# A change to a kernel

A Trainium2 kernel in Tile. Each change is traced through the code before it is run; then its result is given, and at the end why.

## The inputs

From the reference program:

~~~python
D_MODEL = 1024
BATCH = 1
SEQ = 256
DEPTH = 1
CHUNK = 64
Q_BLOCK = 128
MEM_LEN = 256
EPS = 1e-6
DA_HEADS = 4
DA_QK_DIM = D_MODEL // 16
DA_V_DIM = 2 * DA_QK_DIM
DA_QK_COLS = DA_HEADS * 2 * DA_QK_DIM
DA_WIDTH = DA_HEADS * DA_V_DIM
GLA_HEADS = 4
GLA_K_DIM = D_MODEL // 16
GLA_V_DIM = D_MODEL // 8
GLA_QK_COLS = GLA_HEADS * GLA_K_DIM
GLA_WIDTH = GLA_HEADS * GLA_V_DIM
GLA_GATE_RANK = 16
GLA_TAU = 16.0
MIX_WIDTH = DA_WIDTH + GLA_WIDTH
IN_WIDTH = 2 * DA_QK_COLS + DA_WIDTH + 2 * GLA_QK_COLS + 2 * GLA_WIDTH + GLA_GATE_RANK
CROSS_HEADS = 4
CROSS_DIM = D_MODEL // CROSS_HEADS
N_GROUPS = 4
EXPERTS_PER_GROUP = 8
N_EXPERTS = N_GROUPS * EXPERTS_PER_GROUP
TOP_K = 2
D_EXPERT = D_MODEL // 2
EXPERT_BLOCK = 128
HEAD_DIM = 64
MOBA_HEADS = 8
MOBA_BLOCK = 256
MOBA_TOPK = 3
MOBA_Q_CHUNK = 8
DSA_HEADS = 8
DSA_TOPK = 256
DSA_Q_CHUNK = 16
IDX_HEADS = 8
IDX_DIM = 64
X_HEADS = 4
X_HEAD_DIM = 128
ROPE_THETA = 10000.0
RMS_EPS = 1e-6
N_BRANCH = 3
NEG_INF = -jnp.inf
def setup_inputs(seed=0):
    out = dict(first_inputs(seed))
    for name, value in second_inputs(seed + 1).items():
        if name != "x":
            out[name + "_2"] = value
    return out
def setup_inputs(seed=0):
    import zlib
    import numpy as np
    out = dict(_drawn_inputs(seed))
    spreads = {}
    factors = {'da_q_norm': 3.73,
     'lambda_k2': 5.096,
     'da_out_norm': 2.812,
     'gla_gate_b': 3.104,
     'gla_out_norm': 3.799,
     'norm_cross': 8.0,
     'norm_mem': 8.0,
     'cross_q_norm': 8.0,
     'cross_k_norm': 6.621,
     'b_group': 8.0,
     'b_expert': 4.527,
     'g_in_2': 7.54,
     'b_merge_2': 8.0,
     'g_mem_2': 8.0,
     'g_final_2': 2.67}
    for name, (base, spread) in spreads.items():
        noise = np.random.default_rng([zlib.crc32(name.encode()), seed]).standard_normal(out[name].shape)
        drawn = base * np.exp(spread * noise) if base else spread * noise
        out[name] = __import__('jax').numpy.asarray(drawn.astype(out[name].dtype))
    for name, factor in factors.items():
        out[name] = (out[name] * factor).astype(out[name].dtype)
    return out
~~~

## The kernel

This version passes the check below. Parts that the changes do not touch are left out, as marked.

~~~python
from contextlib import ExitStack, nullcontext
import numpy as np
import concourse.bass as bass
import concourse.tile as tile
from concourse import mybir
from concourse._compat import with_exitstack
F32 = mybir.dt.float32
F32R = mybir.dt.float32r
BF = mybir.dt.bfloat16
I32 = mybir.dt.int32
U8 = mybir.dt.uint8
OP = mybir.AluOpType
AF = mybir.ActivationFunctionType
AX = mybir.AxisListType
P = 128
T = 256
D = 1024
PSUM = bass.MemoryType.PSUM
NEG = -1e30
LAM_INIT = 0.8 - 0.6
PRIO = 400
V_MIX, V_CROSS, V_MEM, V_FFN, V_IN2, V_MEM2, V_MERGE = 0, 8, 16, 24, 32, 40, 48
V_DAQ, V_DAK, V_DAO, V_GLAO, V_CQ, V_CK = 72, 73, 74, 75, 76, 78
NVEC = 80
C_ID, C_U, C_IOTA, C_ROW, C_ONE, C_COS, C_SIN, C_CAUS = 0, 128, 256, 320, 321, 449, 577, 705
NCST = 961
M_TRI, M_BLK, M_MSK, M_PAIR = 0, 384, 640, 896
NMX = 898
def shape_constants():
# ... lines 30 to 32 left out
    same = (i[:, None] // 64) == (i[None, :] // 64)
    L = (same & (i[:, None] <= i[None, :])).astype(np.float32)
# ... lines 35 to 58 left out
def tile_layers(ctx: ExitStack, tc: tile.TileContext, A, out, dbg=None, upto=99):
    nc = tc.nc
    V, S, PE, G, SP = nc.vector, nc.scalar, nc.tensor, nc.gpsimd, nc.sync
    R1, R2, R3, UT, K2A, K2B = 5, 6, 1, 8, 26, 31
    REUSE = dict(reuse_waits="tile")
    const = ctx.enter_context(tc.tile_pool(name="const", bufs=1))
    small = ctx.enter_context(tc.tile_pool(name="small", bufs=4))
    ring1 = ctx.enter_context(tc.tile_pool(name="ring1", bufs=1))
    utp = ctx.enter_context(tc.tile_pool(name="utp", bufs=1))
    wspf = ctx.enter_context(tc.tile_pool(name="wspf", bufs=1))
    pmm = ctx.enter_context(tc.tile_pool(name="pmm", bufs=4, space=PSUM))
    psm = ctx.enter_context(tc.tile_pool(name="psm", bufs=4, space=PSUM))
    st = {"ring2": None, "n": 0, "floor": 10 ** 9}
    ORDER = "222222uuuu11111uuu3u"
    def unit(dt=F32):
        if st["ring2"] is None:
            return ring1.tile([P, 2048], dt, tag="w1", name="w1", bufs=R1)
        r = ORDER[st["n"] % len(ORDER)]
        st["n"] += 1
        if r == "u":
            return ut((P, 2048), dt)
        if r == "1":
            return ring1.tile([P, 2048], dt, tag="w1", name="w1", bufs=R1)
        if r == "2":
            return st["ring2"].tile([P, 2048], dt, tag="w2", name="w2", bufs=R2)
        return st["ring3"].tile([P, 2048], dt, tag="w3", name="w3", bufs=R3)
    def mmp(shape=(P, 512)):
        return pmm.tile(list(shape), F32, tag="mm", name="mm")
    def smp(shape=(P, 512)):
        return psm.tile(list(shape), F32, tag="sm", name="sm")
    def tiny(n, dt=F32):
        return small.tile([P, n], dt, tag=f"t{n}", name=f"t{n}", bufs=8 if n < 32 else 3)
    def k2(shape=(P, 512), dt=F32):
        return st["k2"].tile(list(shape), dt, tag="k2", name="k2")
    def ut(shape=(P, 2048), dt=F32, name="ut"):
        return utp.tile(list(shape), dt, tag="ut", name=name, bufs=UT)
    def dump(name, ap):
        if dbg is not None and name in dbg:
            SP.dma_start(dbg[name], ap)
    def open_layer(n, k2n, wn):
        st["wsp"] = tc.alloc_tile_pool(name="wsp" + n, bufs=wn, **REUSE)
        st["k2"] = tc.alloc_tile_pool(name="k2" + n, bufs=k2n, **REUSE)
    def close_layer():
        for k in ("k2", "wsp"):
            st[k].release()
    def w_units(W, c0, n, k0, nd, dmas=1):
        us = []
        for k in range(k0, k0 + nd, 4):
            u = unit()
            v = u[:, :4 * n].rearrange("p (d n) -> p d n", d=4)
            c = 4 // dmas
            for i in range(0, 4, c):
                SP.dma_start(v[:, i:i + c], W[(k + i) * P:(k + i + c) * P, c0:c0 + n].rearrange("(d p) n -> p d n", p=P))
            us.append(v)
        return us
    h = const.tile([P, 2, D], F32, name="h")
    cst = const.tile([P, NCST], F32, name="cst")
# ... lines 116 to 120 left out
        for tt in range(2):
            SP.dma_start(h[:, tt, b * 512:(b + 1) * 512], A["x"][tt * P:(tt + 1) * P, b * 512:(b + 1) * 512])
        us += w_units(A["w_in"], 0, 512, 4 * b, 4, 2)
    mx = tc.alloc_tile_pool(name="mx", bufs=1, **REUSE)
    vec_r = mx.tile([NVEC, P], F32, name="vec_r")
# ... lines 126 to 128 left out
    cstm = mx.tile([P, NMX], F32, name="cstm")
    wgr = mx.tile([P, 128], F32, name="wgr")
    gw = mx.tile([16, 256], F32, name="gw")
    gb = mx.tile([P, 256], F32, name="gb")
    wrt = mx.tile([P, 320], F32, name="wrt")
    brt = const.tile([P, 40], F32, name="brt")
    lamv = mx.tile([P, 4, 64], F32, name="lamv")
    ident = cst[:, C_ID:C_ID + P]
    tri = cstm[:, M_TRI:M_TRI + 384]
    ones = cst[:, C_ONE:C_ONE + P]
    iota = cst[:, C_IOTA:C_IOTA + 32]
    iota1 = cst[:, C_IOTA + 32:C_IOTA + 64]
    U = cst[:, C_U:C_U + P]
    vec = const.tile([P, NVEC], F32, name="vec")
# ... lines 143 to 145 left out
    hb = const.tile([P, 26], F32, name="hb")
# ... lines 147 to 149 left out
    junk_a = const.tile([P, 512], BF, name="junk_a")
    def col(i):
        return vec[:, i:i + 1]
# ... lines 153 to 170 left out
    def rsqrt2(x):
        y, q = tiny(2), tiny(2)
        V.tensor_scalar(y.bitcast(I32), x.bitcast(I32), -0.5, float(0x5f3759df), op0=OP.mult, op1=OP.add)
        for f in (3.0, 12.0, 768.0):
            for c in range(2):
                s = slice(c, c + 1)
                V.scalar_tensor_tensor(q[:, s], y[:, s], y[:, s], x[:, s], op0=OP.mult, op1=OP.mult)
            for c in range(2):
                s = slice(c, c + 1)
                V.scalar_tensor_tensor(y[:, s], q[:, s], f, y[:, s], op0=OP.subtract, op1=OP.mult)
        return y
    def row_ms(src):
        p = tiny(4)
        for b in range(2):
            S.activation(junk_a, src(0, b), AF.Square, scale=1 / 32, accum_out=p[:, 2 * b:2 * b + 1])
            V.scalar_tensor_tensor(junk_a, src(1, b), 1 / 1024, src(1, b), op0=OP.mult, op1=OP.mult,
                                   accum_out=p[:, 2 * b + 1:2 * b + 2])
        return p
    def row_stats(p):
        ss, ev = tiny(2), tiny(2)
        V.scalar_tensor_tensor(ss, p[:, 0:2], 1e-6, p[:, 2:4], op0=OP.add, op1=OP.add)
        G.tensor_scalar(ev, ss, 1e-6, None, op0=OP.mult)
        return rsqrt(ss, 1.0, 2, 0.0), ev
    def rows4(t=None):
        if t is not None:
            return lambda tt, b: t[:, tt, b * 512:(b + 1) * 512]
        ts = [[k2() for _ in range(2)] for _ in range(2)]
        return lambda tt, b: ts[tt][b]
    def load_rows(src):
        r = rows4()
        for tt in range(2):
            for b in range(2):
                SP.dma_start(r(tt, b), src[tt * P:(tt + 1) * P, b * 512:(b + 1) * 512])
        return r
    hss = {}
    def residual(ps, blk):
        for tt in range(2):
            hs = h[:, tt, blk * 512:(blk + 1) * 512]
            V.tensor_tensor(hs, ps[tt], hs, op=OP.add)
        if blk == 0:
            hss["p"] = tiny(4)
        for tt in range(2):
            S.activation(junk_a[:, :512], h[:, tt, blk * 512:(blk + 1) * 512], AF.Square, scale=1 / 32,
                         accum_out=hss["p"][:, 2 * blk + tt:2 * blk + tt + 1])
    def h_rs():
        ss = tiny(2)
        V.scalar_tensor_tensor(ss, hss["p"][:, 0:2], 1e-6, hss["p"][:, 2:4], op0=OP.add, op1=OP.add)
        return rsqrt2(ss)
    def scaled(xn, src, rs):
        for b in range(2):
            V.tensor_scalar(xn(0, b), src(0, b), rs[:, 0:1], None, op0=OP.mult)
            S.activation(xn(1, b), src(1, b), AF.Copy, scale=rs[:, 1:2])
        return xn
    def evac_split(hi, lo, ps, g=None):
        if g is None:
            S.activation(hi, ps, AF.Copy)
            V.tensor_tensor(lo, ps, hi.bitcast(F32), op=OP.subtract)
        else:
            st["ev"] = (S.activation(hi, ps, AF.Copy, scale=g),
                        V.scalar_tensor_tensor(lo, ps, g, hi.bitcast(F32), op0=OP.mult, op1=OP.subtract))
    def ut_pair():
        return ut((P, 8, T), F32R, "uh"), ut((P, 8, T), F32R, "ul")
    def feature_major(xn, v0, pair=None, qs=range(4)):
        uh, ul = pair or ut_pair()
        for q in qs:
            ps = smp((P, 2, T))
            for tt in range(2):
                for dd in range(2):
                    d = 2 * q + dd
                    PE.transpose(ps[:, dd, tt * P:(tt + 1) * P], xn(tt, d // 4)[:, d % 4 * P:(d % 4 + 1) * P], ident)
            for dd in range(2):
                d = 2 * q + dd
                evac_split(uh[:, d], ul[:, d], ps[:, dd], col(v0 + d))
        return uh, ul
    hsrc = rows4(h)
    def w_split(src, fill):
        d, n = src.shape[1:]
        if fill:
            wh = wspf.tile([P, d * n], F32R, tag="whf", name="whf", bufs=2)
            wl = wspf.tile([P, d * n], F32R, tag="wlf", name="wlf", bufs=2)
        else:
            wh = st["wsp"].tile([P, d * n], F32R, tag="whm", name="whm")
            wl = st["wsp"].tile([P, d * n], F32R, tag="wlm", name="wlm")
        wh = wh.rearrange("p (d n) -> p d n", d=d)
        wl = wl.rearrange("p (d n) -> p d n", d=d)
        with tc.high_priority(offset=0 if fill else max(0, min(PRIO, tc.cur_priority - st["floor"]))):
# ... lines 257 to 266 left out
        at = 0
# ... lines 268 to 290 left out
        def __init__(self, uT, W, c0, form):
            self.a, self.form, self.ps, self.k = (uT, W, c0), form, None, 0
            self.us = w_units(W, c0, 512, 0, 8)
        def run(self, n=8):
            n = min(n, 8 - self.k)
            self.ps = gemm(*self.a, 512, self.form, fill=1, ps=self.ps, part=(self.k, n), us=self.us)
            self.k += n
    def gemm_res(uT, W, then=None, halves=(0, 1)):
        ps = [None, None]
        for half in halves:
            for blk in range(2):
                ps[blk] = gemm(uT, W, blk * 512, 512, "A", ps=ps[blk], part=(4 * half, 4),
                               ends=(4 * halves[0], 4 * halves[1] + 3))
        for blk in range(2):
            residual(ps[blk], blk)
            if then:
                then(blk)
    W_IN = A["w_in"]
# ... lines 309 to 318 left out
    msk = mx.tile([P, 256], U8, name="msk")
# ... lines 320 to 326 left out
    grT = mx.tile([16, T], F32, name="grT")
    V.tensor_copy(grT, gps[:16, :T])
    zps = smp((P, 2, 256))
    for tt in range(2):
        PE.matmul(zps[:, tt], grT[:, tt * P:(tt + 1) * P], gw, start=True, stop=True)
    z, az = k2((P, 2, 256)), k2((P, 2, 256))
    for tt in range(2):
        V.scalar_tensor_tensor(z[:, tt], zps[:, tt], rs1[:, tt:tt + 1], gb, op0=OP.mult, op1=OP.add)
    V.scalar_tensor_tensor(az, z, -1.0, z, op0=OP.mult, op1=OP.max)
    S.activation(az, az, AF.Exp, scale=-1.0)
    S.activation(az, az, AF.Ln, bias=1.0)
    la = k2((P, 2, 256))
    V.scalar_tensor_tensor(la, z, 0.0, az, op0=OP.min, op1=OP.subtract)
# ... lines 340 to 344 left out
        V.tensor_scalar(dqT[f], dqps[f], col(V_DAQ), None, op0=OP.mult)
# ... lines 346 to 354 left out
    for tt in range(2):
# ... lines 356 to 361 left out
    V.tensor_scalar(sc_q, rq, 0.125, None, op0=OP.mult)
    V.tensor_scalar(ns_q, rq, -0.125, None, op0=OP.mult)
    Ex = ut((P, 4, 2, T), name="Ex")
    for tt in range(2):
# ... lines 366 to 375 left out
        for tt in range(2):
            V.tensor_tensor(kn_[tt], dkps[tt].rearrange("p (a b) -> p a b", a=8),
                            rk[:, 8 * tt:8 * tt + 8, None].to_broadcast([P, 8, 64]), op=OP.mult)
    Ub, ones_b = const.tile([P, P], BF, name="Ub"), const.tile([P, P], BF, name="ones_b")
# ... lines 380 to 385 left out
    def mem_T():
        mT.extend(feature_major(memx, V_MEM))
        mst.extend(row_stats(row_ms(memx)))
# ... lines 389 to 392 left out
    def mem_gemm(i, n=8):
        if i not in mf:
            mf[i] = Filler(mT, A["w_ckv"], i * 512, "A")
        mf[i].run(n)
    def mem_keys(blk):
        ps = mf[blk].ps
        ss4 = tiny(4)
        mkn[blk] = kn_ = [k2((P, 2, 256)) for _ in range(2)]
        for tt in range(2):
            S.activation(kn_[tt].rearrange("p a b -> p (a b)"), ps[tt], AF.Copy)
        for tt in range(2):
            for hh in range(2):
                S.activation(junk_a[:, :256], kn_[tt][:, hh], AF.Square, accum_out=ss4[:, 2 * tt + hh:2 * tt + hh + 1])
        rk = rsqrt(ss4, 1.0 / 256, 4, mst[1])
        for tt in range(2):
            G.tensor_tensor(kn_[tt], kn_[tt], rk[:, 2 * tt:2 * tt + 2, None].to_broadcast([P, 2, 256]), op=OP.mult)
    def mem_keys_T(blk):
        kn_ = mkn[blk]
        for hh in range(2):
            pt = smp((P, 2, T))
            for tt in range(2):
                for cc in range(2):
                    PE.transpose(pt[:, cc, tt * P:(tt + 1) * P], kn_[tt][:, hh, cc * P:(cc + 1) * P],
                                 ident)
            for cc in range(2):
                S.activation(kT[2 * blk + hh][:, cc], pt[:, cc], AF.Copy, scale=col(V_CK + cc))
    def mem_values(blk):
        ps = mf[2 + blk].ps
        if blk == 0:
            vvs.append(ut((P, 4, 512), name="vv"))
        for tt in range(2):
            S.activation(vvs[0][:, 2 * tt + blk], ps[tt], AF.Copy, scale=mst[0][:, tt:tt + 1])
    dkT = []
    for tt in range(2):
# ... lines 427 to 430 left out
        S.activation(x, ps, AF.Copy, scale=col(V_DAK))
        dkT.append(x)
    R1t = mx.tile([P, T], F32, name="R1t")
    ps = smp((P, 2, P))
    for tt in range(2):
# ... lines 436 to 439 left out
    lt = mx.tile([P, 64], F32, name="lt")
# ... lines 441 to 445 left out
    nlam = const.tile([P, 1], F32, name="nlam")
# ... lines 447 to 485 left out
    def diff_pT(tt):
        pT = []
        for kt in range(tt + 1):
            ps = smp((P, 4, P))
            for hd in range(4):
                PE.transpose(ps[:, hd], smt[tt][hd][0][:, kt * P:(kt + 1) * P], ident)
            p = k2((P, 4, P))
            S.activation(p, ps, AF.Copy)
            pT.append(p)
        pTd.append(pT)
# ... lines 496 to 500 left out
    V.scalar_tensor_tensor(gq, qps[0], 0.125, Rb, op0=OP.mult, op1=OP.mult)
    V.tensor_tensor(gk, qps[1], Rb, op=OP.mult)
    for o, x, e in ((qp, gq, e_pos), (qn, gq, e_neg), (qr, gq, e_run), (kn, gk, e_neg), (kp, gk, e_pos), (kd, gk, e_end)):
        V.tensor_tensor(o, x, e, op=OP.mult)
    gv = [k2() for _ in range(2)]
    vps2 = gemm(u1, W_IN, 2048, 512, "A")
    for tt in range(2):
        S.activation(gv[tt], vps2[tt], AF.Copy, scale=rs1[:, tt:tt + 1])
    diff_scores(1)
    aT = [k2((P, 4, P)) for _ in range(2)]
    for tt in range(2):
# ... lines 512 to 514 left out
        for hp in range(2):
            for w, (kk, qq) in enumerate(((kn, qp), (kp, qn))):
                for r in range(2):
                    rs_ = slice(64 * r, 64 * r + 64)
                    PE.matmul(pss[r][:, w, hp], kk[rs_, hp, tsl], qq[rs_, hp, tsl], start=True, stop=True)
        for r in range(2):
            for w in range(2):
                V.copy_predicated(aT[tt][:, r::2], msk[:, None, w * P:(w + 1) * P].to_broadcast([P, 2, P]), pss[r][:, w])
    kdT = k2((P, 2, 2, P))
    for tt in range(2):
        ps = smp((P, 2, P))
        for f in range(2):
            PE.transpose(ps[:, f], kd[:, f, tt * P:(tt + 1) * P], ident)
        S.activation(kdT[:, tt], ps, AF.Copy)
    mem_T()
    dv = [k2() for _ in range(2)]
    dps = gemm(u1, W_IN, 1024, 512, "A")
    for tt in range(2):
        S.activation(dv[tt], dps[tt], AF.Copy, scale=rs1[:, tt:tt + 1])
    diff_pT(0)
    state = [None]
    for c in range(3):
        rs_ = slice(64 * (c % 2), 64 * (c % 2) + 64)
        ps = smp((P, 2, P))
        for hp in range(2):
            for r in range(2):
                PE.matmul(ps[64 * r:64 * r + 64, hp], kdT[rs_, c // 2, hp, 64 * r:64 * r + 64],
                          gv[c // 2][rs_, (2 * hp + r) * P:(2 * hp + r + 1) * P], start=True, stop=True)
        s = k2((P, 2, P))
        if c == 0:
# ... lines 545 to 554 left out
    for tt in range(2):
        o = k2((P, 4, P))
        pss = [smp((P, 2, P)) for _ in range(2)]
        for hp in range(2):
            for r in range(2):
                hd = 2 * hp + r
                PE.matmul(pss[r][:, hp], aT[tt][:, hd], gv[tt][:, hd * P:(hd + 1) * P], start=True, stop=True)
            for cc in range(2):
                c = 2 * tt + cc
                for r in range(2) if c else ():
                    rs_ = slice(64 * r, 64 * r + 64)
                    PE.matmul(pss[r][64 * cc:64 * cc + 64, hp], qr[rs_, hp, c * 64:c * 64 + 64], state[c][rs_, hp],
                              start=False, stop=True, skip_group_check=True)
        for r in range(2):
            V.tensor_copy(o[:, r::2], pss[r])
# ... lines 570 to 583 left out
    for tt in range(2):
# ... lines 585 to 588 left out
        for hd in range(4):
            S.activation(junk_a[:, :P], ps[:, hd], AF.Square, scale=r8s[tt][:, hd, 0:1],
                         accum_out=ss4[:, 4 * tt + hd:4 * tt + hd + 1])
        dps4.append(ps)
    gt = []
    for tt in range(2):
        t = k2()
        S.activation(t, gps2[tt], AF.Tanh, scale=hr1[:, tt:tt + 1])
        V.scalar_tensor_tensor(t, t, 1.0, gps2[tt], op0=OP.add, op1=OP.mult)
        gt.append(t)
    for tt in range(2):
# ... lines 600 to 606 left out
    for tt in range(2):
# ... lines 608 to 615 left out
    def cat(b, src, g, tt):
        ps = smp((P, 4, P))
        for hd in range(4):
            PE.transpose(ps[:, hd], src[:, hd], ident)
        sl = (slice(None), slice(4 * b, 4 * b + 4), slice(tt * P, (tt + 1) * P))
        evac_split(ch[sl], cl[sl], ps, g)
    ch, cl = ut_pair()
    for tt in range(2):
        cat(1, og[tt], hb[:, 25:26], tt)
    for tt in range(2):
        cat(0, da[tt], hb[:, 24:25], tt)
    uc = []
    def uc_half(b):
        uc[:] = feature_major(hsrc, V_CROSS, uc or None, range(2 * b, 2 * b + 2))
    gemm_res((ch, cl), A["w_o"], uc_half, (1, 0))
    dump("h1", h)
# ... lines 632 to 651 left out
    for hd in range(4):
        for tt in range(2):
            PE.matmul(rq_ps[:, tt, hd:hd + 1], sq[hd][:, tt * P:(tt + 1) * P], ones[:, :1], start=True, stop=True)
    rq = rsqrt(rq_ps.rearrange("p a b -> p (a b)"), 1.0 / 256, 8, evc)
    sc_q, ns_q = tiny(8), tiny(8)
# ... lines 657 to 662 left out
    for hp in range(2):
        for tt in range(2):
# ... lines 665 to 673 left out
            for hh in range(2):
                j = 2 * hp + hh
                S.activation(e[:, hh], ps[:, hh], AF.Exp, bias=nb[:, hh:hh + 1],
                             scale=sc_q[:, 4 * tt + j:4 * tt + j + 1], accum_out=s2[:, hh:hh + 1])
            V.reciprocal(r2, s2)
            for hh in range(2):
# ... lines 680 to 684 left out
    for hd in range(4):
        ps = smp((P, 2, T))
        for tt in range(2):
            for mt in range(2):
                PE.transpose(ps[:, mt, tt * P:(tt + 1) * P], pt_in[hd][tt][:, mt * P:(mt + 1) * P], ident)
        p = wspf.tile([P, 2, T], F32, tag="whf", name="p", bufs=2)
        S.activation(p, ps, AF.Copy)
        ps = smp((P, 2, T))
        for dc in range(2):
# ... lines 694 to 699 left out
    lps = []
    def by_chunk(t):
        v = t.rearrange("p t (b f k) -> p t b k f", b=2, k=4)
        return lambda tt, d: v[:, tt, d // 4, d % 4]
    def rows_T(xfT, x, b):
        for q in range(2 * b, 2 * b + 2):
            ps = smp((P, 2, T))
            for tt in range(2):
                for dd in range(2):
                    d = 2 * q + dd
                    PE.transpose(ps[:, dd, tt * P:(tt + 1) * P], x(tt, d), ident)
            S.activation(xfT[:, 2 * q], ps[:, 0], AF.Copy, scale=col(V_FFN + 2 * q))
            V.tensor_scalar(xfT[:, 2 * q + 1], ps[:, 1], col(V_FFN + 2 * q + 1), None, op0=OP.mult)
    def logits(b):
        rows_T(xfT, by_chunk(h), b)
        if b == 0:
            lps.append(smp((P, 2, 40)))
        for d in range(4 * b, 4 * b + 4):
            for tt in range(2):
                PE.matmul(lps[0][:, tt], xfT[:, d, tt * P:(tt + 1) * P], wrt[:, d * 40:(d + 1) * 40], start=d + tt == 0,
                          stop=d == 7, skip_group_check=True)
    gemm_res((oh, ol), A["w_co"], logits)
    dump("h2", h)
    close_layer()
    mx.release()
    if upto <= 2:
        return
    moeb = tc.alloc_tile_pool(name="moeb", bufs=1, **REUSE)
    st["ring3"] = tc.alloc_tile_pool(name="ring3", bufs=1, **REUSE)
    st["ring2"] = tc.alloc_tile_pool(name="ring2", bufs=1, **REUSE)
    def mt(shape, name, dt=F32):
        return moeb.tile([P] + list(shape), dt, name=name)
    def bc(ap, n):
        return ap[:, :, None].to_broadcast([P, 2, n])
    xnt = mt([2, D], "xn")
    rs = row_stats(hss["p"])[0]
    for b in range(2):
        for tt in range(2):
            S.activation(rows4(xnt)(tt, b), hsrc(tt, b), AF.Copy, scale=rs[:, tt:tt + 1])
    xn = by_chunk(xnt)
    lg = mt([2, 40], "lg")
    for tt in range(2):
        V.scalar_tensor_tensor(lg[:, tt], lps[0][:, tt], rs[:, tt:tt + 1], brt, op0=OP.mult, op1=OP.add)
    vals, vale = mt([2, 8], "vals"), mt([2, 8], "vale")
    G.memset(vals, 3e38)
    G.memset(vale, 3e38)
    pen, mle, ml2 = mt([2, 8], "pen"), mt([2, 32], "mle"), mt([2, 32], "ml2")
    V.tensor_reduce(vals[:, :, 0:1], lg[:, :, :4], axis=AX.X, op=OP.max)
    for tt in range(2):
        V.match_replace(pen[:, tt], vals[:, tt], lg[:, tt, :8], 1e37)
    V.tensor_scalar(pen, pen, 1e36, NEG, op0=OP.is_lt, op1=OP.mult)
    V.tensor_tensor(mle.rearrange("p a (g e) -> p a g e", g=4), lg[:, :, 8:].rearrange("p a (g e) -> p a g e", g=4),
                    pen[:, :, :4, None].to_broadcast([P, 2, 4, 8]), op=OP.add)
    top = mt([2, 8], "top")
    for tt in range(2):
        V.max(top[:, tt], mle[:, tt])
    V.tensor_copy(vale[:, :, :2], top[:, :, :2])
    for tt in range(2):
        V.match_replace(ml2[:, tt], vale[:, tt], mle[:, tt], 1e37)
    M = mt([2, 32], "M", BF)
    V.tensor_scalar(M, ml2, 1e36, None, op0=OP.is_gt)
    pps = smp((P, 2, 32))
    PE.matmul(pps[:, 0], Ub, M[:, 0], start=True, stop=True)
    PE.matmul(pps[:, 1], ones_b, M[:, 0], start=True, stop=False)
    PE.matmul(pps[:, 1], Ub, M[:, 1], start=False, stop=True)
    pos, over = mt([2, 32], "pos"), mt([2, 32], "over")
    V.scalar_tensor_tensor(pos, pps, 1.0, M, op0=OP.add, op1=OP.mult)
    sel = {}
    def gather(q, half):
        if half == 0:
            Dm = moeb.tile([P, 2, 4, 32], F32, tag="Dm", name="Dm", bufs=2)
            for tt in range(2):
                V.tensor_tensor(Dm[:, tt], iota1[:, None, :].to_broadcast([P, 4, 32]),
                                pos[:, tt, 4 * q:4 * q + 4, None].to_broadcast([P, 4, 32]), op=OP.is_equal)
            sel[q] = (Dm, moeb.tile([P, 8, P], F32, tag="xg", name="xg", bufs=2))
        Dm, xg = sel[q]
        ps = smp((P, 4, P))
        for dd in range(4):
            for tt in range(2):
                PE.matmul(ps[:, dd], xn(tt, 4 * half + dd), Dm[:, tt].rearrange("p e s -> p (e s)"),
                          start=tt == 0, stop=tt == 1)
        for dd in range(4):
            d = 4 * half + dd
            if dd % 2:
                S.activation(xg[:, d], ps[:, dd], AF.Copy, scale=col(V_FFN + d))
            else:
                V.tensor_scalar(xg[:, d], ps[:, dd], col(V_FFN + d), None, op0=OP.mult)
    gather(0, 0)
    eg, se, pg = mt([2, 4], "eg"), mt([2], "se"), mt([2], "pg")
    V.tensor_tensor(eg, lg[:, :, :4], vals[:, :, 0:1].to_broadcast([P, 2, 4]), op=OP.subtract)
    S.activation(eg, eg, AF.Exp)
    V.tensor_reduce(se, eg, axis=AX.X, op=OP.add)
    gate, den = mt([2, 32], "gate"), mt([2], "den")
    V.tensor_tensor(gate, mle, vale[:, :, 0:1].to_broadcast([P, 2, 32]), op=OP.subtract)
    S.activation(gate, gate, AF.Exp)
    V.tensor_tensor(gate, gate, M, op=OP.mult)
    V.tensor_reduce(den, gate, axis=AX.X, op=OP.add)
    V.tensor_tensor(den, den, se, op=OP.mult)
    V.reciprocal(pg, den)
    V.tensor_tensor(gate, gate, bc(pg, 32), op=OP.mult)
    V.tensor_scalar(over, pos, 32.5, None, op0=OP.is_gt)
    V.tensor_tensor(over, over, gate, op=OP.mult)
    cps = smp((P, 64))
    for tt in range(2):
        PE.matmul(cps[:32, 0:1], M[:, tt], ones_b[:, :1], start=tt == 0, stop=tt == 1)
    flag = moeb.tile([32, 1], F32, name="flag")
    V.tensor_scalar(flag, cps[:32, 0:1], 32.5, None, op0=OP.is_gt)
    cps = smp((P, 64))
    PE.matmul(cps[:32, 0:1], U[:32, :32], flag, start=True, stop=True)
    ohr = moeb.tile([32, 32], F32, name="ohr")
    V.tensor_scalar(ohr, iota[:32], cps[:32, 0:1], flag, op0=OP.is_equal, op1=OP.mult)
    cps = smp((P, 64))
    PE.matmul(cps[:1, :32], cst[:32, C_ROW:C_ROW + 1], ohr, start=True, stop=True)
    PE.matmul(cps[:1, 32:33], flag, ones[:32, :1], start=True, stop=True)
    lst = moeb.tile([1, 33], I32, name="lst")
    V.tensor_copy(lst, cps[:1, :33])
    loads, loaded = [], []
    def chained():
        return tc.issue_after(st["dma"].ins) if 0 < len(loaded) < len(ORDER) else nullcontext()
    def add_gu(q, k):
        def go(g, j):
            u = unit().rearrange("p (d n) -> p d n", d=4)
            with chained():
                st["dma"] = SP.dma_start(u, A[g][4 * q + j, 4 * k * P:(4 * k + 4) * P, :].rearrange("(p d) n -> p d n", p=P))
            return [u]
        loads.extend([lambda g=g, j=j: go(g, j) for g in ("w_e_gate", "w_e_up") for j in range(4)])
    def add_dn(q, k, fine):
        W = A["w_e_down"]
        def go(j):
            u = unit().rearrange("p (c n) -> p c n", c=2)
            with chained():
                st["dma"] = SP.dma_start(u, W[4 * q + j, 2 * k * P:2 * (k + 1) * P, :].rearrange("(p c) n -> p c n", p=P))
            return [u]
        def go_fine():
            us = [unit().rearrange("p (c n) -> p c n", c=2) for _ in range(4)]
            for cc in range(2):
                for b in range(2):
                    for j in range(4):
                        SP.dma_start(us[j][:, cc, b * 512:(b + 1) * 512],
                                     W[4 * q + j, 2 * k * P:2 * (k + 1) * P, b * 512:(b + 1) * 512]
                                     .rearrange("(p c) n -> p c n", p=P)[:, cc])
            return us
        loads.extend([go_fine] if fine else [lambda j=j: go(j) for j in range(4)])
    for q in range(8):
        for k in range(2):
            add_gu(q, k)
        for k in range(2):
            add_dn(q, k, fine=q == 7 and k == 1)
    def fetch(n):
        while len(loaded) < n:
            loaded.extend(loads.pop(0)())
    def weights(n):
        st["i"] += n
        fetch(st["i"])
        return loaded[st["i"] - n:st["i"]]
    st["i"] = 0
    fetch(len(ORDER))
    def silu_mul(o, gp, up, t):
        S.activation(t, gp, AF.Tanh, scale=0.5)
        V.scalar_tensor_tensor(t, t, 1.0, gp, op0=OP.add, op1=OP.mult)
        V.scalar_tensor_tensor(o, t, 0.5, up, op0=OP.mult, op1=OP.mult)
    def experts(q):
        Dm, xg = sel[q]
        gp, up = mmp(), mmp()
        for k in range(2):
            for g, ps in enumerate((gp, up)):
                us = weights(4)
                for dd in range(4):
                    d = 4 * k + dd
                    for j in range(4):
                        PE.matmul(ps[32 * j:32 * j + 32], xg[:, d, 32 * j:32 * j + 32], us[j][:, dd],
                                  start=d == 0, stop=d == 7, tile_position=(0, 32 * j))
                if q == 0 and k == g == 0:
                    gather(0, 1)
            if q < 7:
                gather(q + 1, k)
        t = wspf.tile([P, 512], F32, tag="whf", name="mt", bufs=2)
        silu_mul(t, gp, up, t)
        t4 = t.rearrange("p (k f c) -> p k c f", k=2, c=2)
        ps = smp((P, 4, P))
        for c in range(4):
            PE.transpose(ps[:, c], t4[:, c // 2, c % 2], ident)
        hT = moeb.tile([P, 4, P], F32, tag="hT", name="hT", bufs=1)
        S.activation(hT, ps, AF.Copy)
        V.tensor_tensor(Dm, Dm, gate[:, :, 4 * q:4 * q + 4, None].to_broadcast([P, 2, 4, 32]), op=OP.mult)
        ps = smp((P, 2, P))
        for tt in range(2):
            PE.transpose(ps[:, tt], Dm[:, tt].rearrange("p e s -> p (e s)"), ident)
        DT = moeb.tile([P, 2, P], F32, tag="DT", name="DT", bufs=1)
        V.tensor_copy(DT, ps)
        dn = [mmp(), mmp()]
        for k in range(2):
            us = weights(4)
            for cc in range(2):
                c = 2 * k + cc
                for b in range(2):
                    for j in range(4):
                        PE.matmul(dn[b][32 * j:32 * j + 32], hT[:, c, 32 * j:32 * j + 32],
                                  us[j][:, cc, b * 512:(b + 1) * 512], start=c == 0, stop=c == 3, tile_position=(0, 32 * j))
        o = [wspf.tile([P, 512], F32, tag="wlf", name="eo", bufs=2) for _ in range(2)]
        S.activation(o[0], dn[0], AF.Copy)
        S.activation(o[1][:, :256], dn[1][:, :256], AF.Copy)
        V.tensor_copy(o[1][:, 256:], dn[1][:, 256:])
        for b in range(2):
            ps = []
            for tt in range(2):
                ps.append(smp())
                PE.matmul(ps[tt], DT[:, tt], o[b], start=True, stop=True)
            if q == 7:
                residual(ps, b)
                u2r[:] = feature_major(hsrc, V_IN2, u2r or None, range(2 * b, 2 * b + 2))
            else:
                for tt in range(2):
                    hs = h[:, tt, b * 512:(b + 1) * 512]
                    V.tensor_tensor(hs, ps[tt], hs, op=OP.add)
    def overflow():
        xfT = ut((P, 8, T), name="xfo")
        ow = moeb.tile([P, 2, 512], F32, tag="xg", name="ow", bufs=2)
        hd_ = [wspf.tile([P, 2, T], F32, tag="wlf", name="eo", bufs=2) for _ in range(2)]
        for t in [xfT, ow] + hd_:
            G.memset(t[:, 0, :1], 0.0)
        n_over = nc.values_load(lst[0:1, 32:33], min_val=0, max_val=15)
        with tc.For_i(0, n_over, 1) as i:
            e = nc.values_load(lst[0:1, bass.ds(i, 1)], min_val=0, max_val=31)
            for b in range(2):
                rows_T(xfT, xn, b)
            gc = mt([2], "gc")
            V.tensor_copy(gc, over[:, :, bass.ds(e, 1)].rearrange("p a b -> p (a b)"))
            pss = [[mmp((P, 2, T)) for _ in range(2)] for _ in range(2)]
            for g, W in enumerate((A["w_e_gate"], A["w_e_up"])):
                for k in range(4):
                    SP.dma_start(ow, W[bass.ds(e, 1), (k // 2) * 512:(k // 2) * 512 + 512, :]
                                 .rearrange("o (p d) n -> p (o d) n", p=P)[:, k % 2 * 2:k % 2 * 2 + 2])
                    for dd in range(2):
                        d = 2 * k + dd
                        for c in range(4):
                            PE.matmul(pss[g][c // 2][:, c % 2], ow[:, dd, c * P:(c + 1) * P], xfT[:, d],
                                      start=d == 0 and c % 2 == 0, stop=d == 7, skip_group_check=True)
            for f in range(2):
                silu_mul(hd_[f], pss[0][f], pss[1][f], hd_[f])
            dn = [[mmp() for _ in range(2)] for _ in range(2)]
            for c in range(4):
                SP.dma_start(ow, A["w_e_down"][bass.ds(e, 1), c * P:(c + 1) * P, :].rearrange("o p (b n) -> p (o b) n", b=2))
                for tt in range(2):
                    for b in range(2):
                        PE.matmul(dn[tt][b], hd_[c // 2][:, c % 2, tt * P:(tt + 1) * P], ow[:, b], start=c == 0, stop=c == 3)
            for tt in range(2):
                for b in range(2):
                    hs = h[:, tt, b * 512:(b + 1) * 512]
                    V.scalar_tensor_tensor(hs, dn[tt][b], gc[:, tt:tt + 1], hs, op0=OP.mult, op1=OP.add)
    m2 = {}
    def mem2_in():
        t = ut((P, 2, D))
        for tt in range(2):
            SP.dma_start(t[:, tt], A["mem_2"][tt * P:(tt + 1) * P])
        m2["x"] = rows4(t)
    def mem2_T():
        m2["T"] = feature_major(scaled(m2["x"], m2["x"], row_stats(row_ms(m2["x"]))[0]), V_MEM2)
    xkv = []
    def mem2_k():
        xkv.append(ut((P, 4, 512), name="xkv"))
        ps = gemm(m2["T"], A["w_mem_kv_2"], 0, 512, "B", fill=1)
        for f in range(2):
            S.activation(xkv[0][:, f], ps[f].rearrange("p a b -> p (a b)"), AF.Copy)
    def mem2_v():
        ps = gemm(m2["T"], A["w_mem_kv_2"], 512, 512, "A", fill=1)
        for tt in range(2):
            S.activation(xkv[0][:, 2 + tt], ps[tt], AF.Copy)
    u2r = []
    for q in range(8):
        experts(q)
        if 1 < q < 6:
            (mem2_in, mem2_T, mem2_k, mem2_v)[q - 2]()
        if q == 0:
            fetch(st["i"] + 12)
            overflow()
    dump("h3", h)
    xkT = [xkv[0][:, f].rearrange("p (a b) -> p a b", a=2) for f in range(2)]
    xv = [xkv[0][:, 2 + tt] for tt in range(2)]
    st["ring2"].release()
    st["ring3"].release()
    st["ring2"] = None
    moeb.release()
    if upto <= 3:
        return
    open_layer("b", K2B, 2)
    W2 = A["w_in_2"]
    rs2 = row_stats(hss["p"])[0]
    u2 = feature_major(scaled(rows4(), hsrc, rs2), V_IN2)
    trig = k2((P, 2, 2, 64))
    for tt in range(2):
        V.tensor_scalar(trig[:, 0, tt], cst[:, C_COS + 64 * tt:C_COS + 64 * tt + 64], rs2[:, tt:tt + 1], None, op0=OP.mult)
        V.tensor_scalar(trig[:, 1, tt], cst[:, C_SIN + 64 * tt:C_SIN + 64 * tt + 64], rs2[:, tt:tt + 1], None, op0=OP.mult)
    def rope(o, ps, tt, late=False):
        n = ps.shape[1]
        cos = trig[:, 0, tt] if late else cst[:, C_COS + 64 * tt:C_COS + 64 * tt + 64]
        sin = trig[:, 1, tt] if late else cst[:, C_SIN + 64 * tt:C_SIN + 64 * tt + 64]
        cos, sin = (t[:, None, :].to_broadcast([P, n, 64]) for t in (cos, sin))
        a, b = k2((P, n, 64)), k2((P, n, 64))
        V.tensor_tensor(a, ps, cos, op=OP.mult)
        V.tensor_tensor(b, ps, sin, op=OP.mult)
        V.tensor_tensor(o[:, :, :32], a[:, :, :32], b[:, :, 32:], op=OP.add)
        V.tensor_tensor(o[:, :, 32:], a[:, :, 32:], b[:, :, :32], op=OP.add)
    def heads(ps):
        return ps.rearrange("p (a b) -> p a b", b=64)
    def roped_T(c0):
        ps = gemm(u2, W2, c0, 512, "A")
        r = []
        for tt in range(2):
            o = k2((P, 8, 64))
            rope(o, heads(ps[tt]), tt)
            r.append(pairs_T(o))
        return r
    def pairs_T(o):
        pt = smp((P, 4, P))
        for p in range(4):
            PE.transpose(pt[:, p], o[:, 2 * p:2 * p + 2].rearrange("p a b -> p (a b)"), ident)
        x = k2((P, 4, P))
        S.activation(x, pt, AF.Copy)
        return x
    ps0 = gemm(u2r, W2, 4096, 320, "A")
# ... lines 1021 to 1023 left out
    for tt in range(2):
        o, ik2 = k2((P, 8, 64)), k2((P, 2, 64))
        rope(o[:, :5], heads(ps0[tt][:, :320]), tt, True)
        rope(o[:, 5:8], heads(ps1[tt][:, :192]), tt, True)
        rope(ik2[:, :1], heads(ps1[tt][:, 192:256]), tt, True)
        V.tensor_copy(ik2[:, 1], ik2[:, 0])
        w = tiny(8)
# ... lines 1031 to 1038 left out
    for tt in range(2):
        nk = (tt + 1) * P
        acc = accs[tt]
        for p0 in range(0, 4, 4 // (tt + 1)):
            n = 4 // (tt + 1)
            pss = [smp((P, n, nk)) for _ in range(2)]
            for p in range(n):
                for r in range(2):
                    rs_ = slice(64 * r, 64 * r + 64)
                    PE.matmul(pss[r][:, p], iqT[tt][rs_, p0 + p], ikT[rs_, :nk], start=True, stop=True)
            for r in range(2):
                rl = k2((P, n, nk))
                S.activation(rl, pss[r], AF.Relu)
                for p in range(n):
# ... lines 1053 to 1055 left out
                    else:
                        V.scalar_tensor_tensor(acc, rl[:, p], wq[tt][:, g:g + 1], acc, op0=OP.mult, op1=OP.add)
        V.tensor_tensor(acc, acc, cst[:, C_CAUS + 256 - nk:C_CAUS + 256], op=OP.add)
    def top64(tt, n):
        for _ in range(n):
            t8 = tiny(8)
            V.max(t8, accs[tt])
            V.match_replace(accs[tt], t8, accs[tt], -3e38)
    def top_mask(tt):
        nk = (tt + 1) * P
        V.tensor_scalar(dmask[tt], accs[tt], -2e38, NEG, op0=OP.is_ge, op1=OP.mult)
        V.tensor_tensor(dmask[tt], dmask[tt], cst[:, C_CAUS + 256 - nk:C_CAUS + 256], op=OP.min)
    def gate_T(c0):
        ps = gemm(u2, W2, c0, 512, "B")
        r = []
        for f in range(2):
            t = k2((P, 2, T))
            S.activation(t, ps[f], AF.Tanh, scale=0.5)
            V.scalar_tensor_tensor(t, t, 1.0, ps[f], op0=OP.add, op1=OP.mult)
            r.append(t)
        return r
    def split4(ps2, sg):
        yh = [k2((P, 2, T), F32R) for _ in range(2)]
        yl = [k2((P, 2, T), F32R) for _ in range(2)]
        for f in range(2):
            y = k2((P, 2, T))
            V.scalar_tensor_tensor(y, ps2[f], 0.5, sg[f], op0=OP.mult, op1=OP.mult)
            S.activation(yh[f], y, AF.Copy)
            V.tensor_tensor(yl[f], y, yh[f].bitcast(F32), op=OP.subtract)
        return yh, yl
    class Chunks:
        def __init__(self, ts):
            self.ts = ts
        def __getitem__(self, ix):
            p, d = ix[0], ix[1]
            return self.ts[d // 2][(p, d % 2) + tuple(ix[2:])]
    def attend(qT, kT, v, masks):
        pT = [[None] * 2 for _ in range(2)]
        for tt in range(2):
# ... lines 1095 to 1098 left out
            for p0 in range(0, 4, n):
                pss = [smp((P, n, nk)) for _ in range(2)]
                for p in range(n):
                    for kt in range(tt + 1):
                        for r in range(2):
                            rs_ = slice(64 * r, 64 * r + 64)
                            PE.matmul(pss[r][:, p, kt * P:(kt + 1) * P], qT[tt][rs_, p0 + p], kT[kt][rs_, p0 + p],
                                      start=True, stop=True)
                for r in range(2):
                    x = k2((P, n, nk))
                    for p in range(n):
                        hd = 2 * (p0 + p) + r
                        V.tensor_tensor_reduce(x[:, p], pss[r][:, p], masks[tt], 1.0, -3e38, OP.add, OP.max, m8[:, hd:hd + 1])
                        V.tensor_scalar(nb[:, hd:hd + 1], m8[:, hd:hd + 1], -0.125, None, op0=OP.mult)
                        S.activation(x[:, p], x[:, p], AF.Exp, bias=nb[:, hd:hd + 1], scale=0.125,
                                     accum_out=s8[:, hd:hd + 1])
                        V.reciprocal(r8[:, hd:hd + 1], s8[:, hd:hd + 1])
                        V.tensor_scalar(x[:, p], x[:, p], r8[:, hd:hd + 1], None, op0=OP.mult)
                        e[hd] = x[:, p]
            for kt in range(tt + 1):
                pT[tt][kt] = []
                for hh in range(2):
# ... lines 1121 to 1123 left out
                    x = k2((P, 4, P))
                    S.activation(x, pt, AF.Copy)
                    pT[tt][kt].append(x)
        ys = []
# ... lines 1128 to 1139 left out
    def plain(c0):
        ps = gemm(u2, W2, c0, 512, "A")
        r = []
        for tt in range(2):
            x = k2()
            S.activation(x, ps[tt], AF.Copy)
            r.append(x)
        return r
    uacc = ut((P, 8, T), name="uacc")
    def branch(i, y, W, blk, first):
        gp = gemm(u2, W2, 5704 + i * D + blk * 512, 512, "B")
        tg = []
        for f in range(2):
            t = k2((P, 2, T))
            for cc in range(2):
                S.activation(t[:, cc], gp[f][:, cc], AF.Tanh, scale=0.5,
                             bias=hb[:, 8 * i + 4 * blk + 2 * f + cc:8 * i + 4 * blk + 2 * f + cc + 1])
            tg.append(t)
# ... lines 1158 to 1171 left out
    top64(1, 2)
    caus = [cst[:, C_CAUS + 128:C_CAUS + 256], cst[:, C_CAUS:C_CAUS + 256]]
    ym = split4(attend(mqT, mkT, mv, caus), mg)
    dqT = roped_T(2048)
# ... lines 1176 to 1178 left out
    for tt in range(2):
# ... lines 1180 to 1185 left out
    for f in range(2):
        S.activation(xqT[f], ps[f], AF.Copy)
    xgt = gate_T(5192)
    e = [[None] * 2 for _ in range(4)]
    isc = float(128.0 ** -0.5)
    for tt in range(2):
        m4, s4, nb, r4 = tiny(4), tiny(4), tiny(4), tiny(4)
        for f in range(2):
            ps = smp((P, 2, T))
            for hh in range(2):
                PE.matmul(ps[:, hh], xqT[f][:, hh, tt * P:(tt + 1) * P], xkT[f][:, hh], start=True, stop=True)
            c2 = slice(2 * f, 2 * f + 2)
            V.tensor_reduce(m4[:, c2], ps, axis=AX.X, op=OP.max)
            V.tensor_scalar(nb[:, c2], m4[:, c2], -isc, None, op0=OP.mult)
            x = k2((P, 2, T))
            for hh in range(2):
                j = 2 * f + hh
                S.activation(x[:, hh], ps[:, hh], AF.Exp, bias=nb[:, j:j + 1], scale=isc, accum_out=s4[:, j:j + 1])
            V.reciprocal(r4[:, c2], s4[:, c2])
            for hh in range(2):
# ... lines 1206 to 1209 left out
    for hd in range(4):
        ps = smp((P, 2, T))
        for tt in range(2):
            for m in range(2):
                PE.transpose(ps[:, m, tt * P:(tt + 1) * P], e[hd][tt][:, m * P:(m + 1) * P], ident)
        p = k2((P, 2, T))
        S.activation(p, ps, AF.Copy)
        if hd % 2 == 0:
            ys.append(smp((P, 2, T)))
# ... lines 1219 to 1235 left out
    S.dma_start(gfin, bass.AP(tensor=A["g_final"].tensor, offset=A["g_final"].offset, ap=[[0, P], [1, D]]))
    hg = [k2() for _ in range(2)]
    for tt in range(2):
        V.tensor_tensor(hg[tt], h[:, tt, :512], gfin[:, :512], op=OP.mult)
    rs = h_rs()
    V.tensor_scalar(rs, rs, -1.0 / 8192, None, op0=OP.mult)
    for tt in range(2):
        S.activation(hg[tt], hg[tt], AF.Copy, scale=rs[:, tt:tt + 1])
# ... lines 1244 to 1272 left out
_INS = ("x", "mem", "mem_2", "vecs", "cst", "cstm", "lam", "gw", "gb", "w_gr", "w_rt", "b_rt", "g_final",
        "w_in", "w_o", "w_cq", "w_ckv", "w_co", "w_e_gate", "w_e_up", "w_e_down", "w_in_2", "w_mem_kv_2",
        "w_up_moba_2", "w_up_dsa_2", "w_up_cross_2", "w_out_2")
def kernel(**inputs):
    import concourse.bacc as bacc
    from concourse.bass_utils import run_bass_kernel_spmd
    arrays = pack(inputs)
    nc = bacc.Bacc("TRN2", target_bir_lowering=False, num_devices=1)
    A = {k: nc.dram_tensor(k, arrays[k].shape, mybir.dt.from_np(arrays[k].dtype), kind="ExternalInput").ap()
         for k in _INS}
    out = nc.dram_tensor("out", (T, D), F32, kind="ExternalOutput").ap()
    with tile.TileContext(nc) as tc:
        tile_layers(tc, A, out)
    r = run_bass_kernel_spmd(nc, [{k: arrays[k] for k in _INS}], core_ids=[0])
    return r.results[0]["out"].reshape(1, T, D)
~~~

## The check

Each version is built for the chip and then run in the instruction-level simulator with its race detector on. The run must end, and the outputs must be finite and agree with the reference within bounds. A version can fail by a data race, a semaphore race, a deadlock, NaN or inf, wrong values, a read of memory that it has not written, or a refusal by the build. The simulator fills memory that was never written with NaN and refuses most reads of bytes that still belong to an earlier tile. Tile gives a tile its slot at its first write; tiles of one tag take their slots in the order in which the code first writes them, while other ready work may be reordered; a deadlock over slots is found when the kernel is built. The race detector takes semaphore waits and drains, with what follows from them, as order. Queue order serves between TensorE's matmuls and transposes, except in the row-tile case below; on another engine it does not order a compute instruction's write after an earlier compute instruction's read, whatever the distance. It also counts as data races, when nothing orders them, two engines on one PSUM bank and 32-partition quadrant, reads included; two matmuls from different row tiles of one tiling mode into one bank and quadrant; and two Pool instructions in which different Q7 cores both read or both write the same 16 partitions, the cores being counted from each operand's start partition. A wait on an engine's compute instruction covers its earlier compute instructions. Most reads of SBUF or PSUM bytes last written under another tensor's name are refused, padding included.

## Change 1, to the kernel above

~~~diff
--- before.py
+++ after.py
@@ -735,8 +735,10 @@
     rs = row_stats(hss["p"])[0]
     for b in range(2):
         for tt in range(2):
-            S.activation(rows4(xnt)(tt, b), hsrc(tt, b), AF.Copy, scale=rs[:, tt:tt + 1])
-    xn = by_chunk(xnt)
+            S.activation(xnt[:, tt, b * 512:(b + 1) * 512].rearrange("p (k f) -> p k f", k=4),
+                         hsrc(tt, b).rearrange("p (f k) -> p k f", k=4), AF.Copy, scale=rs[:, tt:tt + 1])
+    def xn(tt, d):
+        return xnt[:, tt, d * P:(d + 1) * P]
     lg = mt([2, 40], "lg")
     for tt in range(2):
         V.scalar_tensor_tensor(lg[:, tt], lps[0][:, tt], rs[:, tt:tt + 1], brt, op0=OP.mult, op1=OP.add)
@@ -799,20 +801,6 @@
     V.tensor_tensor(gate, gate, bc(pg, 32), op=OP.mult)
     V.tensor_scalar(over, pos, 32.5, None, op0=OP.is_gt)
     V.tensor_tensor(over, over, gate, op=OP.mult)
-    cps = smp((P, 64))
-    for tt in range(2):
-        PE.matmul(cps[:32, 0:1], M[:, tt], ones_b[:, :1], start=tt == 0, stop=tt == 1)
-    flag = moeb.tile([32, 1], F32, name="flag")
-    V.tensor_scalar(flag, cps[:32, 0:1], 32.5, None, op0=OP.is_gt)
-    cps = smp((P, 64))
-    PE.matmul(cps[:32, 0:1], U[:32, :32], flag, start=True, stop=True)
-    ohr = moeb.tile([32, 32], F32, name="ohr")
-    V.tensor_scalar(ohr, iota[:32], cps[:32, 0:1], flag, op0=OP.is_equal, op1=OP.mult)
-    cps = smp((P, 64))
-    PE.matmul(cps[:1, :32], cst[:32, C_ROW:C_ROW + 1], ohr, start=True, stop=True)
-    PE.matmul(cps[:1, 32:33], flag, ones[:32, :1], start=True, stop=True)
-    lst = moeb.tile([1, 33], I32, name="lst")
-    V.tensor_copy(lst, cps[:1, :33])
     loads, loaded = [], []
     def chained():
         return tc.issue_after(st["dma"].ins) if 0 < len(loaded) < len(ORDER) else nullcontext()
@@ -873,6 +861,8 @@
                     gather(0, 1)
             if q < 7:
                 gather(q + 1, k)
+            if q == k == 0:
+                sel["crowded"] = crowded()
         t = wspf.tile([P, 512], F32, tag="whf", name="mt", bufs=2)
         silu_mul(t, gp, up, t)
         t4 = t.rearrange("p (k f c) -> p k c f", k=2, c=2)
@@ -912,7 +902,23 @@
                 for tt in range(2):
                     hs = h[:, tt, b * 512:(b + 1) * 512]
                     V.tensor_tensor(hs, ps[tt], hs, op=OP.add)
-    def overflow():
+    def crowded():
+        cps = smp((P, 64))
+        for tt in range(2):
+            PE.matmul(cps[:32, 0:1], M[:, tt], ones_b[:, :1], start=tt == 0, stop=tt == 1)
+        flag = moeb.tile([32, 1], F32, name="flag")
+        V.tensor_scalar(flag, cps[:32, 0:1], 32.5, None, op0=OP.is_gt)
+        cps = smp((P, 64))
+        PE.matmul(cps[:32, 0:1], U[:32, :32], flag, start=True, stop=True)
+        ohr = moeb.tile([32, 32], F32, name="ohr")
+        V.tensor_scalar(ohr, iota[:32], cps[:32, 0:1], flag, op0=OP.is_equal, op1=OP.mult)
+        cps = smp((P, 64))
+        PE.matmul(cps[:1, :32], cst[:32, C_ROW:C_ROW + 1], ohr, start=True, stop=True)
+        PE.matmul(cps[:1, 32:33], flag, ones[:32, :1], start=True, stop=True)
+        lst = moeb.tile([1, 33], I32, name="lst")
+        V.tensor_copy(lst, cps[:1, :33])
+        return lst
+    def overflow(lst):
         xfT = ut((P, 8, T), name="xfo")
         ow = moeb.tile([P, 2, 512], F32, tag="xg", name="ow", bufs=2)
         hd_ = [wspf.tile([P, 2, T], F32, tag="wlf", name="eo", bufs=2) for _ in range(2)]
@@ -971,8 +977,8 @@
         if 1 < q < 6:
             (mem2_in, mem2_T, mem2_k, mem2_v)[q - 2]()
         if q == 0:
-            fetch(st["i"] + 12)
-            overflow()
+            fetch(st["i"] + len(ORDER) - 1)
+            overflow(sel["crowded"])
     dump("h3", h)
     xkT = [xkv[0][:, f].rearrange("p (a b) -> p a b", a=2) for f in range(2)]
     xv = [xkv[0][:, 2 + tt] for tt in range(2)]
~~~

### Trace

**1. The diff, hunk by hunk.**
- `xnt` is written permuted. Its output view is `"p (k f) -> p k f"`, its input view is `"p (f k) -> p k f"`, and `xn` becomes a function returning a contiguous 128-column slice.
- The block computing `flag`, `ohr` and `lst` leaves its place before `loads`. It used three `smp` tiles (tag `sm`), three `moeb` tiles, five kinds of matmul and three VectorE operations.
- `experts` calls `crowded()` when `q == k == 0`, after `gather(1, 0)`, and keeps the result in `sel["crowded"]`.
- `crowded()` is that block as a function returning `lst`; `overflow` takes `lst` as an argument.
- After `experts(0)`, the prefetch goes from `fetch(st["i"] + 12)` to `fetch(st["i"] + len(ORDER) - 1)`. This touches tags `w2`, `w3` and `ut`.

**2. Does the permuted `xnt` give the same chunks?**
The old `by_chunk(xnt)(tt, d)` read elements `b*512 + f*4 + k` with b = d // 4 and k = d % 4, for f = 0..127.

The new write puts source element `b*512 + f*4 + k` at `b*512 + k*128 + f`. `xn(tt, d)` reads columns d\*128 to d\*128+127, which is `b*512 + k*128 + f`.
- d = 0 gives source columns 0, 4, ..., 508.
- d = 5 gives b = 1, k = 1 and source columns 513, 517, ....
- d = 7 gives 515, ..., 1023.

These match the old chunks. Each ACTIVATE has shape [128, 4, 128] on both sides, with fp32 SBUF operands whose partitions come from dim 0. `hsrc(tt, b)` is a [128, 512] slice, so the split k = 4 gives f = 128.

The four writes cover all 1024 columns of both `tt`, so nothing unwritten is read by `gather` or by `rows_T(xfT, xn, b)` in the overflow loop. Both call `x(tt, d)` with two arguments, which the new function accepts. `logits` still uses `by_chunk(h)`, whose definition remains.

**3. Is everything that `crowded` reads written, and is the name bound?**
`crowded` is defined after `experts` but before the loop `for q in range(8)`, so the closure finds it at call time. `M`, `ones_b`, `U`, `iota`, `ones` and `cst` were all written earlier. `flag`, `ohr` and `lst` are allocated once each. `overflow(sel["crowded"])` runs after `experts(0)`, so the key exists. The integer keys of `sel` do not clash with the string.

**4. Do the moved `smp` tiles exhaust the tag `sm`?**
There are four slots. `gather(1, 0)` uses one `ps`, evacuated by its own ACT and VectorE operations. Then come three `cps`, each read by the next VectorE operation in the function, and then `gather(1, 1)` takes another. No reader of these lies behind a later `sm` writer it depends on, so each slot is returned. `mmp` tiles `gp` and `up` are in another pool. The matmul operands and shapes are those of the removed block.

**5. What does the removed block leave unordered?**
Only `lst` leaves it, and its single reader is `nc.values_load(lst[0:1, ...])` in `overflow`. The write `V.tensor_copy(lst, cps[:1, :33])` precedes that read in the traced code under the same tile, so the dependency is tracked as before.

**6. How many weight units are live after the new fetch?**
`ORDER = "222222uuuu11111uuu3u"` has 20 letters: six 2s at positions 0–5, u at 6–9, five 1s at 10–14, u at 15–17, 3 at 18 and u at 19. That makes eight u, matching `UT = 8`.

First, `fetch(20)` loads units 0–19. `experts(0)` calls `weights(4)` four times for gate and up and twice for down, so `st["i"]` = 24 and 24 units are loaded. With each `go` returning one unit, the new call is `fetch(24 + 19)` = `fetch(43)`, which loads units 24–42.

Can these loads get slots? Unit n reuses the place of unit n − 20, so units 24–42 reuse the places of 4–22. All of those are read inside `experts(0)`, since it consumes 0–23. The loads alone therefore do not block.

**7. Which `ut` slots are free when `overflow` starts?**
Units 24–42 cover positions 4–19 and then 0–2. Their u units are 26, 27, 28, 29, 35, 36, 37 and 39: eight of them. All of them are first read by `weights` in `experts(1)`, which consumes units 24–47. Hence all eight `ut` slots hold unread weights.

`overflow` opens with `xfT = ut((P, 8, T), name="xfo")`, a ninth tile in the same tag. Its first write is `G.memset(t[:, 0, :1], 0.0)` for `t` in `[xfT, ow] + hd_`.

Before the change, `fetch(36)` loaded 24–35, so the live u units were 26–29 and 35: five, leaving three slots for `xfT`.

**8. Can `xfT` wait for a release from `experts(1)`?**
The first release must come from the matmuls that read unit 26 in `experts(1)`, traced after `overflow`. Between them stands `with tc.For_i(0, n_over, 1) as i:`, a dynamic loop whose body writes `xfT` through `rows_T(xfT, xn, b)` and reads it in its matmuls. The memset is traced before the loop, and `experts(1)` after it. The loop needs `xfT`, and work following the loop cannot run before the loop.

Could the scheduler give `xfT` a slot ahead of a weight unit? Tiles of one tag are first written in code order, and units 26–39 are written by the DMAs of `fetch`, traced before the memset. So no. Could `n_over` = 0 help? The memset stands outside the loop, and slots are settled when the kernel is built, whatever the trip count.

The cycle is: the memset of `xfT` waits on a reader of a u unit in `experts(1)`; that reader follows the loop; the loop follows the memset.

**9. The other buffers of `overflow`.**
`ow` shares tag `xg` with two slots; `sel[0]`'s is finished and `sel[1]`'s is live, so one is free. `hd_` takes both `wlf` slots after `eo` of `experts(0)` has been read. Neither adds a fault. `gc` and the `mmp` tiles keep their earlier use.

**10. Weighing.**
The permutation and the moved overflow list close in steps 2–5. The wider prefetch occupies all eight `ut` slots across the dynamic loop that needs a ninth, on every schedule. Lines left out (for example in `gemm`) do not take part, as `gemm` is not called between these points. The forecast is a deadlock over slots, found when the kernel is built.

Verdict before the run: it deadlocks (chance of passing: 3 in 100).

### Result

The version deadlocked.

~~~text
DeadlockException: Deadlock detected!
Tile Dm_3333 (needed by I-3334, InstTensorTensor from kernel.py::774) is waiting for a slot of tag 'Dm' (without tag= or offset=, a tile's tag is its name) of pool 'moeb' (bufs=2); all of that tag's slots are held by Dm_2731, Dm_3143.
Tile xfo_2921 (needed by I-2925, InstMemset from kernel.py::926) is waiting for a slot of tag 'ut' of pool 'utp' (bufs=8); all of that tag's slots are held by ut_2887, ut_2889, ut_2891, ut_2893, ut_2905, ut_2907, ut_2909, ut_2913.
Tile w2_3242 (needed by I-3243, InstDMACopy from kernel.py::819) is waiting for a slot of tag 'w2' (without tag= or offset=, a tile's tag is its name) of pool 'ring2' (bufs=6); all of that tag's slots are held by w2_2883, w2_2885, w2_2915, w2_2917, w2_2919, w2_3224.
Tile w1_3289 (needed by I-3290, InstDMACopy from kernel.py::811) is waiting for a slot of tag 'w1' (without tag= or offset=, a tile's tag is its name) of pool 'ring1' (bufs=5); all of that tag's slots are held by w1_2895, w1_2897, w1_2899, w1_2901, w1_2903.
Tile w3_3354 (needed by I-3355, InstDMACopy from kernel.py::811) is waiting for a slot of tag 'w3' (without tag= or offset=, a tile's tag is its name) of pool 'ring3' (bufs=1); all of that tag's slots are held by w3_2911.
If the tiles on a line above must be live at the same time, raise bufs= for their tag or give some of them another tag.
  line 1290, in kernel: with tile.TileContext(nc) as tc:
~~~

## Trying a fix

Steps 7 and 8 found this: `xfo_2921` waits on tag `ut`, its `bufs=8` held by `ut_2887` to `ut_2913`, eight unread weights. The prefetch must leave one slot: stopping before unit 39 keeps the widening and takes no further SBUF space.

~~~diff
--- before.py
+++ after.py
@@ -978,5 +978,5 @@
             (mem2_in, mem2_T, mem2_k, mem2_v)[q - 2]()
         if q == 0:
-            fetch(st["i"] + len(ORDER) - 1)
+            fetch(st["i"] + len(ORDER) - 5)
             overflow(sel["crowded"])
     dump("h3", h)
~~~

`fetch(39)` loads units 24 to 38. Their `ut` units are 26 to 29 and 35 to 37, seven of eight, so `xfT` takes the place of unit 19, read in `experts(0)`. Unit 39 then follows `xfT` and gets a slot after the loop. The other rings hold weights that the loop does not need. The remaining risk is a fault in the moved overflow list that the deadlock hid; steps 2 to 5 make that small. Chance of passing: 92 in 100.

The patched version passed the check.

The passing run confirms that one free `ut` slot ends the deadlock, without testing the moved overflow list alone; the patched version was not run on a chip. The patch cures the fault for the check. "keeps the widening" is only partly true: 15 units are prefetched, where the kernel had 12 and the change 19. Another place would be `UT`, at the price of space for a ninth tile; that was not tried.

## Why change 1 failed

The code's `bufs=UT` and the stated order of first writes decide the case. The readers that would free a slot are held behind the loop by tag `mm`: `gp` and `up` of `experts(1)` follow the loop's `pss` and `dn`, and the matmuls into `pss` read `xfT`. Before the change, `fetch(st["i"] + 12)` stopped at unit 35 and left three free slots.

On a chip. The build stops while the instructions are being ordered, so no program exists and nothing reaches a chip.

The trace in hindsight. The forecast was right. Steps 6 and 7 decided it: the unit range and the eight u units are recounted as correct. Step 1 is false in "five kinds of matmul": the removed block has four matmul statements, which issue five matmuls because the first runs for two values of `tt`. Step 5 is wrong in "single reader": two `nc.values_load` calls read `lst`. Step 8 is false in "work following the loop cannot run before the loop": the message shows `Dm_3143` and `w2_3224`, both traced after the loop, already holding slots while the memset of `xfT` waits. Its cycle stands for another reason, the order of first writes in tag `mm`. The patched version keeps the permuted `xnt` and the moved `crowded()`, so what steps 2 to 5 conclude of their safety holds under this check.

To carry over. When a prefetch is deepened ahead of a loop or other work that takes tiles of the same tag, count the tiles of that tag written earlier whose last readers must wait for that work, and add the tiles of the tag that the work and its setup hold at once; if the sum exceeds `bufs`, the build deadlocks. A tile whose readers merely stand after the work in the code, with nothing that makes them wait for it, does not count.
